# A change to a kernel

A Trainium2 kernel in raw Bass. Each change is traced through the code before it is run; then its result is given, and at the end why.

## The inputs

From the reference program:

~~~python
D_MODEL = 1024
BATCH = 1
SEQ = 512
DEPTH = 2
DEC_BATCH = 8
DEC_SEQ = 16
PAST_LEN = 256
CHUNK = 64
N_EVEN = (DEPTH + 1) // 2
N_ODD = DEPTH // 2
RMS_EPS = 1e-6
LN_EPS = 1e-5
CONF_DIM = 512
CONF_WIDTH = 31
SSD_HEADS = 8
SSD_HEAD_DIM = 64
SSD_DIM = SSD_HEADS * SSD_HEAD_DIM
SSD_STATE = 128
SSD_GROUPS = 2
SSD_CONV = 4
SSD_XBC = SSD_DIM + 2 * SSD_GROUPS * SSD_STATE
SSD_CHUNK = CHUNK
EV_PROJ = 2 * CONF_DIM + SSD_DIM + SSD_XBC + SSD_HEADS
EV_MIX = CONF_DIM + SSD_DIM
SC_DIM = 512
SC_WIDTH = 3
FOX_HEADS = 8
FOX_HEAD_DIM = 64
FOX_DIM = FOX_HEADS * FOX_HEAD_DIM
Q_BLOCK = 128
OD_PROJ = 3 * SC_DIM + 3 * FOX_DIM + FOX_HEADS
OD_MIX = SC_DIM + FOX_DIM
MEM_TOKENS = 256
MEM_HEADS = 4
MEM_HEAD_DIM = 128
MEM_DIM = MEM_HEADS * MEM_HEAD_DIM
FFN_DIM = -(-8 * D_MODEL // (3 * 256)) * 256
kernel_name = 'hybrid_stream_encoder_step'
~~~

The reference program's inputs, by name, type and shape:

~~~text
x_prompt: float32 [1, 512, 1024]
x_sample: float32 [8, 16, 1024]
state_conf_conv: float32 [1, 8, 30, 512]
state_ssd_conv: float32 [1, 8, 3, 1024]
state_ssd: float32 [1, 8, 8, 64, 128]
state_sconv: float32 [1, 8, 2, 512]
cache_fox_k: float32 [1, 8, 256, 8, 64]
cache_fox_v: float32 [1, 8, 256, 8, 64]
cache_fox_logf: float32 [1, 8, 256, 8]
cache_mem_k: float32 [2, 8, 256, 4, 128]
cache_mem_v: float32 [2, 8, 256, 4, 128]
mem_prompt: float32 [1, 256, 1024]
norm_mix_g: float32 [2, 1024]
norm_cross_g: float32 [2, 1024]
norm_mem_g: float32 [2, 1024]
norm_ffn_g: float32 [2, 1024]
ev_w_in: float32 [1, 1024, 2568]
ev_w_out: float32 [1, 1024, 1024]
conf_dw_w: float32 [1, 31, 512]
conf_dw_b: float32 [1, 512]
conf_ln_g: float32 [1, 512]
conf_ln_b: float32 [1, 512]
ssd_conv_w: float32 [1, 4, 1024]
ssd_conv_b: float32 [1, 1024]
ssd_dt_bias: float32 [1, 8]
ssd_a_log: float32 [1, 8]
ssd_d: float32 [1, 8]
ssd_norm_g: float32 [1, 512]
od_w_in: float32 [1, 1024, 3080]
od_w_out: float32 [1, 1024, 1024]
sconv_w: float32 [1, 3, 512]
fox_q_norm_g: float32 [1, 64]
fox_k_norm_g: float32 [1, 64]
fox_f_bias: float32 [1, 8]
xa_wq: float32 [2, 1024, 512]
xa_wk: float32 [2, 1024, 512]
xa_wv: float32 [2, 1024, 512]
xa_wo: float32 [2, 512, 1024]
xa_q_norm_g: float32 [2, 128]
xa_k_norm_g: float32 [2, 128]
ffn_w1: float32 [2, 1024, 2816]
ffn_w3: float32 [2, 1024, 2816]
ffn_w2: float32 [2, 2816, 1024]
~~~

## The kernel

This version passes the check below. Parts that the changes do not touch are left out, as marked.

~~~python
from contextlib import ExitStack
import numpy as np
import concourse.bass as bass
from concourse import mybir
F32 = mybir.dt.float32
F32R = mybir.dt.float32r
BF16 = mybir.dt.bfloat16
ALU = mybir.AluOpType
ACT = mybir.ActivationFunctionType
AX_X = mybir.AxisListType.X
P = 128
D = 1024
KD = D // P
SEQ, REQ, STEP = 512, 8, 16
NS = REQ * STEP
T = SEQ + NS
# ... lines 17 to 21 left out
CONF, CW = 512, 31
XBC, XW = 1024, 4
SC, SW = 512, 3
NH = 8
HD = 64
MH, MT = 4, 256
CPROMPT, CREQ = CW - 1 + SEQ, CW - 1 + STEP
CONF_ROW = CPROMPT + REQ * CREQ
XPROMPT, XREQ = XW - 1 + SEQ, XW - 1 + STEP
XBC_ROW = XPROMPT + REQ * XREQ
SPROMPT, SREQ = SW - 1 + SEQ, SW - 1 + STEP
SC_ROW = SPROMPT + REQ * SREQ
NCH = T // P
NSEG = SEQ // P + REQ
KALL = PAST + STEP
NEG = -1e30
RING = 4
WCH = 2048
LAYERS = 2
# ... lines 41 to 44 left out
for _n, _w in (("ident", P), ("ones", P), ("half", P), ("identb", P // 2), ("cmaskb", P // 2), ("lmaskb", P // 2),
               ("smaskb", P // 2), ("selb", 2 * P), ("hotb", NH), ("d8", NH), ("nd16", P), ("odd", 2),
               ("r16", P), ("m16", STEP)):
# ... lines 48 to 64 stand in the diff
TILE0 = {k: v[0] for k, v in TILE.items() if k != "_"}
APPLIED, NORM, _a, _m = {}, [], 0, 0
for _n, _c in ([("mem", 16), ("mix0", 8)] + [(f"mk{l}.{j}", 0) for l in range(2) for j in range(4)]
# ... lines 68 to 71 left out
    _a, _m = _a + _c, _m + (_c == 0)
# ... lines 73 to 84 stand in the diff
    CHUNKS.extend(("w_" + name, i, width, ends(i)) for i in range(count))
def _pairs(tile):
    return lambda i: TILE0[tile] + 2 * i + 2
def _cross_ffn(l):
    _chunks("q" + l, 2, WCH, _pairs("q" + l))
    _chunks("wo" + l, 4, 4 * 256, _pairs("wo" + l))
    for half in "ab":
        for name in ("up" + l + half, "down" + l + half):
            PIECE0[name] = PIECE0["_"]
# ... lines 94 to 105 stand in the diff
for _n, _c in (("cgu", 4), ("gb", 2), ("fqk", 4)):
    PIECE0[_n] = PIECE0["_"]
    PIECE0["_"] += 2 * _c
# ... lines 109 to 114 stand in the diff
    FOX.insert(_at, ("run", _p, 0))
# ... lines 116 to 123 left out
NX = 10
SCALE_X = 128 ** -0.5
QUARTERS = [(e, hp) for e in range(2) for hp in range(2)]
def build(nc, dram):
    ctx = ExitStack()
    with ctx:
        def sb(name, shape):
            return ctx.enter_context(nc.sbuf_tensor(name, shape, F32))
        def sem(name):
            return ctx.enter_context(nc.semaphore(name))
        const = sb("const", [P, CONST["_"]])
        par = sb("par", [P, PAR["_"]])
        def cst(name, rows=P):
            o, n = CONST[name]
            return const[0:rows, o:o + n]
        def cstb(name, rows=P):
            return cst(name, rows).bitcast(BF16)
        def pr(name, i=0, rows=P):
            o = PAR[name][0] + i
            return par[0:rows, o:o + 1]
# ... lines 144 to 146 left out
        sq = work[:, 0:2, :]
        rstd = sb("rstd", [P, 2, T])
        tmp = work[:, 2:4, :]
        mkT = sb("mkT", [P, LAYERS, MH, MT])
        mv = sb("mv", [P, LAYERS, 2, 512])
        small = sb("small", [P, 8])
        hot = ctx.enter_context(nc.sbuf_tensor("hot", [P, 2 * NH + 1 + P], F32R))
        csb = ctx.enter_context(nc.sbuf_tensor("cs_parts", [P, T], BF16))
        stats = sb("stats", [P, 2, 8])
        csend = sb("csend", [NH, NSEG])
        cdiag = sb("cdiag", [NH, NSEG, NH])
        decay = sb("decay", [P, NSEG, NH])
        toks = sb("toks", [P, 2, NCH, NH])
# ... lines 160 to 193 left out
        aglu = r(4, CONF_ROW)
        xbcp = r(KD, XBC_ROW)
        scan_room = r.at
        zs = r(4, T)
        memx = arena[:, scan_room:scan_room + KD * MT].rearrange("p (k m) -> p k m", k=KD)
        acc = r(4, T)
        xbcc = r(KD, T)
        xbcc_at = r.at - KD * T
        memh = arena[:, xbcc_at:xbcc_at + LAYERS * KD * MT].rearrange("p (l k m) -> p l k m", l=LAYERS, k=KD)
        hT = r(512)
# ... lines 204 to 209 stand in the diff
        Pm = [r(NH, P)]
# ... lines 211 to 224 left out
        cgu = front[:, CGU_AT:HS1_AT].rearrange("p (j s) -> p j s", j=4)
        r = Region(HS1_AT - KD * T + 2 * KD * T + 4 * KD * P)
# ... lines 227 to 233 stand in the diff
        kc = [r(2, 4, PAST)]
# ... lines 235 to 249 left out
        wf = work[:, :, :].rearrange("p a b -> p (a b)")
# ... lines 251 to 256 left out
        G = [ctx.enter_context(nc.psum_tensor(f"G{i}", [P, 1024], F32)) for i in range(2)]
        S = ctx.enter_context(nc.psum_tensor("S", [P, 2, 512], F32))
        Q = ctx.enter_context(nc.psum_tensor("Q", [P, 2, 512], F32))
        QF = Q[:, :, :].rearrange("p a b -> p (a b)")
# ... lines 261 to 270 left out
        ones_in, const_in, par_in, mem_in, pads_in = map(
            sem, ("ones_in", "const_in", "par_in", "mem_in", "pads_in"))
        x_in = [sem(f"x_in{i}") for i in range(KD // 2)]
        chunk_in = [sem(f"chunk_in{i}") for i in range(RING)]
        tile_done = sem("tile_done")
        read = [sem(f"read{i}") for i in range(2)]
# ... lines 277 to 280 left out
        sq_ready, sq_used = sem("sq_ready"), sem("sq_used")
        added = sem("added")
        stat_read, rstd_ready = sem("stat_read"), sem("rstd_ready")
        applied = sem("applied")
# ... lines 285 to 291 stand in the diff
            sem, ("scan_x", "scan_b", "scan_l", "scan_e", "scan_y", "scan_s", "scan_run"))
        btok_ready, lm_ready, ee_ready, run_off = map(sem, ("btok_ready", "lm_ready", "ee_ready", "run_off"))
# ... lines 294 to 304 left out
        values_in = [sem(f"values_in{i}") for i in range(2)]
        xcache_in = [sem(f"xcache_in{i}") for i in range(4)]
        sc_out = sem("sc_out")
        sc_in, flog_in, f_abs, f_log, f_ready, gbc = map(
            sem, ("sc_in", "flog_in", "f_abs", "f_log", "f_ready", "gbc"))
        block = ctx.enter_context(nc.Block())
        CONV_OUTS = 8 + 16
        SCAN_OUTS = CONV_OUTS + 2 + 2
        ODD_OUTS = SCAN_OUTS + 3
        def tile_wait(eng, n):
            eng.wait_ge(tile_done, n + 1)
        def read_wait(eng, n):
            eng.wait_ge(read[n % 2], n // 2 + 1)
# ... lines 318 to 383 left out
        @block.gpsimd
        def _(pool):
            stores = [0]
            def store(dst, src):
                pool.dma_start(dst, src).then_inc(outs, 16)
                stores[0] += 1
            def stores_landed():
                pool.wait_ge(outs, 16 * stores[0])
            pool.wait_ge(x_in[-1], 16)
            for j in range(4):
                pool.dma_start(aglu[:, j, CPROMPT:].rearrange("p (r t) -> p r t", r=REQ)[:, :, 0:CW - 1],
                               dram["conf_state"][:, j]).then_inc(pads_in, 16)
# ... lines 396 to 422 stand in the diff
            read_wait(pool, TILE0["mv1"] + 1)
            store(dram["o_mv"], mv[:, :, :, :])
            pool.wait_ge(state_ready, NCH - 1)
# ... lines 426 to 449 left out
            tile_wait(pool, TILE0["fv"] + NCH - 1)
# ... lines 451 to 471 left out
            tile_wait(pool, TILE0["fqk"] + 7)
# ... lines 473 to 503 left out
        def _(pe):
            nsq, nready, nstat = [0], [0], [0]
            nS, nQ = [0, 0], [0, 0]
            def mm(out, lhsT, rhs, start, stop, **kw):
                return nc.tensor.matmul(out, lhsT, rhs, start=start, stop=stop, **kw)
            def chunk(c):
                pe.wait_ge(chunk_in[c % RING], 16 * (c // RING + 1))
                return c % RING
# ... lines 512 to 518 stand in the diff
                    if normed is not None:
                        pe.wait_ge(applied, normed + k)
                    w = ring[:, wslot, k * cols + col:k * cols + col + P]
                    first, last = k == 0, k == KT - 1
# ... lines 523 to 528 stand in the diff
                    begin(n, before)
# ... lines 530 to 542 left out
            def rows(buf):
                return lambda k: buf[:, k, :]
# ... lines 545 to 567 left out
            def projections(name, tiles, KT, rhs, cols=256, after=None, norm=None):
                normed = APPLIED[norm] - KD + 1 if norm else None
                for n in range(tiles):
                    if n % 2 == 0:
                        s = chunk(CHUNK[name] + n // 2)
                    project(TILE0[name] + n, s, n % 2 * P, KT, rhs, cols=cols, normed=None if n else normed)
                    if after:
                        after(n)
            def residual_stat(norms):
                pe.wait_ge(added, SUM_ADDS * (norms + 1))
# ... lines 578 to 594 stand in the diff
                    mm(out[:, 0:256], lhs(k), ring[:, sa, k * 256:(k + 1) * 256], k == 0, k == KD - 1,
                       skip_group_check=True)
                    m = mm(out[:, 256:512], lhs(k), ring[:, sc, k * 256:(k + 1) * 256], False, k == KD - 1,
                           skip_group_check=True)
# ... lines 599 to 626 stand in the diff
            pe.wait_ge(de_ready, 1)
# ... lines 628 to 639 stand in the diff
                fr = slice(c * P, (c + 1) * P)
# ... lines 641 to 706 left out
            def run_states(step):
# ... lines 708 to 711 left out
                for gr in range(2):
                    for i in range(2):
                        rows = slice(64 * (step // 2) + 32 * i, 64 * (step // 2) + 32 * i + 32)
                        m = mm(S[:, i, gr * 256:(gr + 1) * 256], brun[rows, step % 2, gr * P:(gr + 1) * P],
                               xdte[RUN % 2][rows, gr * 256:(gr + 1) * 256], True, True)
# ... lines 717 to 724 stand in the diff
                    scan_ahead(c + 1)
# ... lines 726 to 754 left out
            for i in range(2, 8):
                if i % 2 == 0:
                    s = chunk(CHUNK["evout"] + i // 2)
                project(n + i, s, i % 2 * P, KD, rows(h))
# ... lines 759 to 765 stand in the diff
                pe.wait_ge(stat_read, nstat[0])
# ... lines 767 to 830 left out
# ... lines 831 to 837 stand in the diff
# ... lines 838 to 844 left out
                    def down(j, i=0, before=None):
                        n, p = t0 + j, i * 4 + (p0 + 2 * j)
                        split_product(n, 0, p, KS, gs, before=before, stop=False)
                        read_wait(pe, t0 - 1)
                        split_product(n, 1, p + 1, HALF - KS, gs, start=KS)
                    with pe.Fori(0, KD // 2) as i:
# ... lines 851 to 862 stand in the diff
# ... lines 863 to 981 left out
        def _(act):
            nsq, nsum, nstat, nself = [0], [0], [0], [0]
            def A(*a, **k):
                return nc.scalar.activation(*a, **k)
            def own(ins):
                ins.then_inc(act_self, 1)
                nself[0] += 1
                act.wait_ge(act_self, nself[0])
            def square(src, width=T):
                if nsq[0] >= 2:
                    act.wait_ge(sq_used, SUMMED[nsq[0] - 2])
                A(sq[:, nsq[0] % 2, 0:width], src, ACT.Square).then_inc(sq_ready, 1)
                nsq[0] += 1
            def sums(tiles):
                nsum[0] += tiles
                act.wait_ge(sq_used, nsum[0])
                m = nstat[0]
                if m >= 2:
                    by_pool, count = NORM[m - 2]
                    act.wait_ge(mk_applied if by_pool else applied, count)
                nstat[0] += 1
                return rstd[:, m % 2, :]
            def inv_std(tiles, scale, eps=0, width=T):
                r = sums(tiles)[:, 0:width]
                A(r, QF[:, 0:width], ACT.Ln, scale=scale, bias=small[:, eps:eps + 1]).then_inc(stat_read, 1)
                act.wait_ge(stat_read, nstat[0])
                A(r, r, ACT.Exp, scale=-0.5).then_inc(rstd_ready, 1)
            def log_exp_table():
                nc.scalar.preload_act_table_set("natural_log_exp_and_others")
            def residual_inv_std(tiles):
                inv_std(tiles, 1.0 / D)
            def evacuate(dst, n, func=ACT.Copy, width=T, out=G):
                tile_wait(act, n)
                A(dst, out[n % 2][:, 0:width], func).then_inc(read[n % 2], 1)
# ... lines 1016 to 1025 left out
            def high_part(name, u, s, done, count, i=0):
# ... lines 1027 to 1029 left out
                act.wait_ge(done, count)
# ... lines 1031 to 1037 stand in the diff
                    act.wait_ge(added, SUM_ADDS * norms + max(1, j - 2))
                    A(sq[:, nsq[0] % 2, :], x[:, j, :], ACT.Square).then_inc(sq_ready, 1)
                    nsq[0] += 1
            def residual_squares(norms, name, after=None):
                for j in range(KD):
                    residual_square(norms, TILE0[name] + j, j)
                    if after:
                        after(j)
                residual_inv_std(2)
# ... lines 1047 to 1049 left out
            for k in range(KD):
                square(memx[:, k, :], MT)
# ... lines 1052 to 1109 stand in the diff
            def chunk_squares(c):
                fr = slice(c * P, (c + 1) * P)
                act.wait_ge(gated, c + 1)
                A(work[:, :, fr], h[:, 4:8, fr], ACT.Square).then_inc(gn_squared, 1)
# ... lines 1114 to 1143 left out
            def cross_and_ffn(l):
# ... lines 1145 to 1163 left out
                for it in range(NX + 2):
                    if it < NX:
# ... lines 1166 to 1172 stand in the diff
                    A(hs[:, 0, k, :], raw_tile(k), ACT.Copy).then_inc(h_hi, 1)
# ... lines 1174 to 1177 left out
                for half in "ab":
# ... lines 1179 to 1194 left out
                    for j in range(KD):
                        nxt = (down, j + 1) if j < KD - 1 else (f"up{l}b", 0)
                        if j < KD - 1 or half == "a":
# ... lines 1198 to 1205 stand in the diff
                act.wait_ge(applied, APPLIED["mix1"] - KD + k + 1)
                A(hs1[:, 0, k, :], h[:, k, :], ACT.Copy).then_inc(h1_hi, 1)
            t0 = TILE0["cgu"]
            def high_part1(q):
                if q < len(PIECES1):
                    high_part(*PIECES1[q], tile_done, t0 + max(0, q - 1))
# ... lines 1212 to 1222 stand in the diff
                evacuate(tmp[:, j % 2, :], t0 + 2 * j, out=GF)
# ... lines 1224 to 1247 left out
            for it in range(NFOX + 2):
                if it < NFOX:
# ... lines 1250 to 1256 stand in the diff
            v = nc.vector
            nself, nnorm, nadd = [0], [0], [0]
            def own(ins):
                ins.then_inc(dve_self, 1)
                nself[0] += 1
                dve.wait_ge(dve_self, nself[0])
# ... lines 1263 to 1280 left out
            def add_square(name, j):
                if j < 2:
                    return
                m = nnorm[0]
# ... lines 1285 to 1291 stand in the diff
                    v.tensor_tensor(total, total, sq[:, (j - 1) % 2, :], ALU.add).then_inc(added, 1)
                nadd[0] += 1
# ... lines 1294 to 1306 left out
            norm([(memh[:, l, k, :], memx[:, k, :]) for l in range(2) for k in range(KD)],
# ... lines 1308 to 1313 stand in the diff
                n = TILE0["dt"]
                tile_wait(dve, n)
                v.tensor_scalar(dtb[:, 1, :], G[n % 2][0:NH, 0:T], pr("dtb", 0, NH), None, ALU.add)\
                    .then_inc(read[n % 2], 1)
                read_wait(dve, n)
                v.scalar_tensor_tensor(out=dtb[:, 2, :], in0=dtb[:, 1, :], scalar=-1.0, in1=dtb[:, 1, :],
                                       op0=ALU.mult, op1=ALU.max).then_inc(dt_abs, 1)
            def subtract_mean():
                m = nnorm[0]
                dve.wait_ge(rstd_ready, m + 1)
                for k in range(4):
                    v.tensor_tensor(acc[:, k, :], acc[:, k, :], rstd[:, m % 2, :], ALU.subtract)\
                        .then_inc(applied, 1)
                nnorm[0] += 1
            taps_done = [0]
            def conv_taps(count):
                for at in range(taps_done[0], taps_done[0] + count):
# ... lines 1331 to 1336 left out
                    else:
                        dve.wait_ge(conv, at - 1)
                        ins = v.scalar_tensor_tensor(out=out, in0=src, scalar=tap, in1=out,
# ... lines 1340 to 1344 left out
            for j in range(4):
# ... lines 1346 to 1349 left out
                v.tensor_tensor(a, tmp[:, j % 2, 0:SEQ], G[(n + 1) % 2][:, 0:SEQ], ALU.mult)
# ... lines 1351 to 1363 stand in the diff
                for w in range(XW):
                    for i in range(2):
                        src = padded(xbcp, j, 0, XPROMPT, XREQ, w)[i]
                        if w == 0:
                            ins = v.tensor_scalar(out[i], src, pr("xw", j * XW), pr("xb", j), ALU.mult, ALU.add)
                        else:
                            dve.wait_ge(xconv, done - 1)
                            ins = v.scalar_tensor_tensor(out=out[i], in0=src, scalar=pr("xw", j * XW + w),
# ... lines 1372 to 1417 stand in the diff
            four = lambda ap: ap.rearrange("p (j l) -> p j l", j=4)
            def scan_inputs(c):
# ... lines 1420 to 1427 left out
                for gr in range(2):
                    dve.wait_ge(lm_ready, 2 * c + gr + 1)
                    ins = v.tensor_tensor(Pm[b][:, 4 * gr:4 * gr + 4, :], Lm[:, 4 * gr:4 * gr + 4, :],
# ... lines 1431 to 1457 left out
                ins = v.tensor_scalar(skip[:, j, :], cst("ident"), pr("dskip", j), None, ALU.mult)
# ... lines 1459 to 1597 left out
            v.tensor_scalar(fl, G[n % 2][0:NH, 0:T], pr("fb", 0, NH), None, ALU.add).then_inc(read[n % 2], 1)
# ... lines 1599 to 1736 left out
def _weights(w, width=256):
# ... lines 1738 to 1762 left out
    hot = rows8 == eight
# ... lines 1764 to 1774 left out
    par = np.zeros((P, PAR["_"]), f32)
# ... lines 1776 to 1849 left out
    dram = {k[3:]: nc.dram_tensor(k, v.shape, F32, kind="ExternalInput").ap() for k, v in arrays.items()}
    for k, s in out_shapes.items():
        dram[k] = nc.dram_tensor(k, s, F32, kind="ExternalOutput").ap()
# ... lines 1853 to 1859 left out
    fv = r["o_fv"].transpose(1, 0, 2).reshape(T, NH, HD)
# ... lines 1861 to 1874 left out
~~~

## The check

Each version is built for the chip and then run in the instruction-level simulator with its race detector on. The run must end, and the outputs must be finite and agree with the reference within bounds. A version can fail by a data race, a semaphore race, a deadlock, NaN or inf, wrong values, a read of memory that it has not written, or a refusal by the build. The simulator fills memory that was never written with NaN and refuses most reads of bytes that still belong to an earlier tile.

## Change 1, to the kernel above

~~~diff
--- before.py
+++ after.py
@@ -48,17 +48,17 @@
     _place(CONST, _n, _w)
 EARLY = 2 * P
 PAR = {}
-for _n, _w in (("mix0", KD), ("mix1", KD), ("cross0", KD), ("cross1", KD), ("mem0", KD), ("mem1", KD),
+for _n, _w in (("wdt", KD * NH), ("wf", KD * NH), ("mix0", KD), ("mix1", KD), ("cross0", KD), ("cross1", KD), ("mem0", KD), ("mem1", KD),
                ("ffn0", KD), ("ffn1", KD), ("cw", 4 * CW), ("cb", 4), ("lng", 4), ("lnb", 4),
                ("xw", KD * XW), ("xb", KD), ("gn", 4), ("sw", 4 * SW), ("fq", 1), ("fk", 1),
                ("xq0", 1), ("xq1", 1), ("xk0", 1), ("xk1", 1), ("dskip", 4),
-               ("dtb", 1), ("alog", 1), ("fb", 1), ("wdt", KD * NH), ("wf", KD * NH)):
+               ("dtb", 1), ("alog", 1), ("fb", 1)):
     _place(PAR, _n, _w)
 TILE = {}
-for _n, _c in (("mk0", 4), ("mv0", 2), ("mk1", 4), ("mv1", 2), ("glu", 8), ("xbc", 8), ("dt", 1), ("z", 4),
-               ("tok", 2), ("evout", 8),
+for _n, _c in (("mk0", 4), ("mv0", 2), ("glu", 8), ("dtp", 1), ("mk1", 4), ("dt", 1), ("mv1", 2), ("xbc", 8),
+               ("za", 2), ("tok", 1), ("zb", 2), ("evout", 8),
                ("q0", 4), ("xo0", 10), ("xt0", 2), ("wo0", 8), ("up0a", KH), ("down0a", 8), ("up0b", KH), ("down0b", 8),
-               ("f", 1), ("fv", NCH), ("cgu", 8), ("gb", 4), ("fqk", 8),
+               ("fp", 1), ("fv", NCH), ("f", 1), ("cgu", 8), ("gb", 4), ("fqk", 8),
                ("odout", 8),
                ("q1", 4), ("xo1", 10), ("xt1", 2), ("wo1", 8), ("up1a", KH), ("down1a", 8), ("up1b", KH), ("down1b", 8)):
     _place(TILE, _n, _c)
@@ -73,12 +73,12 @@
     APPLIED[_n] = _a
     NORM.append((_c == 0, _m if _c == 0 else _a))
 SUMMED, _s = [], 0
-for _squares, _sums in ([(8, 8)] * 2 + [(1, 1)] * 8 + [(0, 4), (4, 4), (0, 2), (0, 2), (8, 2)] + [(1, 1)] * 4
+for _squares, _sums in ([(8, 8), (8, 2)] + [(1, 1)] * 8 + [(0, 1), (4, 1), (0, 2), (0, 2), (8, 2)] + [(1, 1)] * 4
                         + [(8, 2)] * 2 + [(1, 1)] * 8 + [(8, 2)] + [(1, 1)] * 4 + [(8, 2)]):
     SUMMED += [_s + max(1, k + 1 - _squares + _sums) for k in range(_squares)]
     _s += _sums
 SUM_ADDS = KD - 2
-SQUARE0 = {"evout": 28, "wo0": 40, "down0b": 48, "odout": 64, "wo1": 76}
+SQUARE0 = {"x": 8, "evout": 28, "wo0": 40, "down0b": 48, "odout": 64, "wo1": 76}
 CHUNKS, CHUNK, PIECE0 = [], {}, {"_": 0}
 def _chunks(name, count, width, ends):
     CHUNK[name] = len(CHUNKS)
@@ -94,12 +94,14 @@
             count, width = (HALF, WCH) if name[0] == "u" else (KD, HALF * P)
             PIECE0["_"] += 2 * count
             _chunks(name, count, width, lambda i: -(PIECE0[name] + 2 * i + 2))
-for _l in "01":
-    _chunks("mk" + _l, 2, WCH, _pairs("mk" + _l))
-    _chunks("mv" + _l, 2, WCH, lambda i, t="mv" + _l: TILE0[t] + 2)
+def _memory(l):
+    _chunks("mk" + l, 2, WCH, _pairs("mk" + l))
+    _chunks("mv" + l, 2, WCH, lambda i: TILE0["mv" + l] + 2)
+_memory("0")
 _chunks("glu", 4, WCH, _pairs("glu"))
+_memory("1")
 _chunks("xbc", 4, WCH, _pairs("xbc"))
-_chunks("z", 2, WCH, _pairs("z"))
+_chunks("z", 2, WCH, lambda i: TILE0["z" + "ab"[i]] + 2)
 _chunks("evout", 4, WCH, _pairs("evout"))
 _cross_ffn("0")
 _chunks("fv", 2, WCH, lambda i: TILE0["fv"] + NCH)
@@ -109,6 +111,10 @@
     _chunks(_n, _c, WCH, lambda i, p=PIECE0[_n]: -(p + 2 * i + 2))
 _chunks("odout", 4, WCH, _pairs("odout"))
 _cross_ffn("1")
+def xbc_tile(j):
+    return TILE0["xbc"] + j
+def z_tile(j):
+    return TILE0["z" + "ab"[j // 2]] + j % 2
 FQK = [0, 4, 1, 5, 2, 6, 3, 7]
 FOX = [("prompt", j, qt) for j in range(NH // 2) for qt in range(4)]
 for _p, _at in enumerate((6, 10, 14, 17)):
@@ -204,6 +210,7 @@
         xdt, xdte, btok = [r(512)], [r(512)], [r(256)]
         dt_rows = r(4, T)
         dtb = dt_rows[0:NH]
+        dt_parts = dt_rows[:, 3, :]
         r = Region()
         h0T = r(REQ, 512)
         Lm = r(NH, P)
@@ -227,7 +234,8 @@
         fqk = r(8, T)
         fv = r(NCH, 512)
         fl = r(T, rows=NH)
-        fx = r(T, rows=NH)
+        f_parts = r(T)
+        fx = f_parts[0:NH]
         fcp = mv[0:NH, 0, 0, :]
         split_end = HS1_AT + KD * T + 4 * KD * P
         r = Region(HS1_AT - KD * T)
@@ -285,7 +293,7 @@
         mk_applied, pool_self = sem("mk_applied"), sem("pool_self")
         small_ready, outs = sem("small_ready"), sem("outs")
         conv, xconv, xbc_done = sem("conv"), sem("xconv"), sem("xbc_done")
-        mixed = sem("mixed")
+        mixed, conv_added, h_free = map(sem, ("mixed", "conv_added", "h_free"))
         dt_abs, dt_log, cs_ready, de_ready = map(sem, ("dt_abs", "dt_log", "cs_ready", "de_ready"))
         state_in, gated, gn_squared = map(sem, ("state_in", "gated", "gn_squared"))
         scan_x, scan_b, scan_l, scan_e, scan_y, scan_s, scan_run = map(
@@ -396,27 +404,32 @@
             for j in range(KD):
                 pool.dma_start(xbcp[:, j, XPROMPT:].rearrange("p (r t) -> p r t", r=REQ)[:, :, 0:XW - 1],
                                dram["xbc_state"][:, j]).then_inc(pads_in, 16)
-            for i in range(LAYERS * MH):
-                key = mkT[:, i // MH, i % MH, :]
-                pool.wait_ge(rstd_ready, i + 3)
-                nc.gpsimd.tensor_tensor(key, key, rstd[:, i % 2, 0:MT], ALU.mult).then_inc(pool_self, 1)
-                pool.wait_ge(pool_self, i + 1)
-                nc.gpsimd.tensor_scalar(key, key, pr(f"xk{i // MH}"), 1.0, ALU.mult, ALU.mult)\
-                    .then_inc(mk_applied, 1)
+            def memory_keys(l):
+                for i in range(l * MH, (l + 1) * MH):
+                    key = mkT[:, l, i % MH, :]
+                    pool.wait_ge(rstd_ready, i + 3)
+                    nc.gpsimd.tensor_tensor(key, key, rstd[:, i % 2, 0:MT], ALU.mult).then_inc(pool_self, 1)
+                    pool.wait_ge(pool_self, i + 1)
+                    nc.gpsimd.tensor_scalar(key, key, pr(f"xk{l}"), 1.0, ALU.mult, ALU.mult)\
+                        .then_inc(mk_applied, 1)
+            memory_keys(0)
             pool.wait_ge(pads_in, 16 * 12)
             for j in range(4):
                 read_wait(pool, TILE0["glu"] + 2 * j + 1)
                 store(dram["o_conf_p"][:, j], aglu[:, j, SEQ:SEQ + CW - 1])
                 store(dram["o_conf_s"][:, j], aglu[:, j, CPROMPT:].rearrange(
                     "p (r t) -> p r t", r=REQ)[:, :, STEP:])
+            memory_keys(1)
             for j in range(KD):
-                read_wait(pool, TILE0["xbc"] + j)
+                if j == 6:
+                    pool.wait_ge(outs, 16 * (8 + 2))
+                    pool.wait_ge(conv, 8 * CW)
+                    pool.wait_ge(xbc_done, 1)
+                    pool.dma_start(h0T, dram["ssd_state"]).then_inc(state_in, 16)
+                read_wait(pool, xbc_tile(j))
                 store(dram["o_xbc_p"][:, j], xbcp[:, j, SEQ:SEQ + XW - 1])
                 store(dram["o_xbc_s"][:, j], xbcp[:, j, XPROMPT:].rearrange(
                     "p (r t) -> p r t", r=REQ)[:, :, STEP:])
-            stores_landed()
-            pool.wait_ge(xbc_done, KD)
-            pool.dma_start(h0T, dram["ssd_state"]).then_inc(state_in, 16)
             pool.wait_ge(mk_applied, LAYERS * MH)
             store(dram["o_mk"], mkT[:, :, :, :])
             read_wait(pool, TILE0["mv1"])
@@ -512,7 +525,7 @@
             def begin(n, before=None):
                 pe.wait_ge(read[n % 2], n // 2 if before is None else before)
                 return G[n % 2]
-            def project(n, wslot, col, KT, rhs, cols=256, width=T, normed=None):
+            def project(n, wslot, col, KT, rhs, cols=256, width=T, normed=None, halfway=None):
                 out = begin(n)
                 wide = min(512, width)
                 for k in range(KT):
@@ -523,6 +536,8 @@
                     m = mm(out[:, 0:wide], w, rhs(k)[:, 0:wide], first, last)
                     if width > 512:
                         m = mm(out[:, 512:width], w, rhs(k)[:, 512:width], first, last)
+                    if halfway is not None and k == KT // 2 - 1:
+                        m.then_inc(halfway, 1)
                 m.then_inc(tile_done, 1)
             def split_product(n, slot, p, KT, rhs, weights=ws, before=None, normed=None, start=0, stop=True):
                 if start == 0:
@@ -578,17 +593,23 @@
                 nready[0] += KD - 1
                 stat(0, 2, ones, src=rstd[:, nstat[0] % 2, :])
                 stat(1, 2, ones)
-            def narrow(name, wname, normed=None):
-                out = begin(TILE0[name])
+            def narrow(n, wname, normed=None):
+                out = begin(n)
                 pe.wait_ge(par_in, 16)
-                o = PAR[wname][0]
                 for k in range(KD):
                     if normed is not None:
                         pe.wait_ge(applied, normed + k)
-                    w = par[:, o + k * NH:o + (k + 1) * NH]
-                    mm(out[0:NH, 0:512], w, h[:, k, 0:512], k == 0, k == KD - 1)
-                    m = mm(out[0:NH, 512:T], w, h[:, k, 512:T], k == 0, k == KD - 1)
+                    q, o = k % 4, PAR[wname][0] + k * NH
+                    rows, w = slice(32 * q, 32 * q + 32), par[:, o:o + 32]
+                    mm(out[rows, 0:512], w, h[:, k, 0:512], k < 4, k >= 4, tile_position=(0, 32 * q))
+                    m = mm(out[rows, 512:T], w, h[:, k, 512:T], k < 4, k >= 4, tile_position=(0, 32 * q))
                 m.then_inc(tile_done, 1)
+            def narrow_sum(n, n_parts, parts):
+                out = begin(n)
+                read_wait(pe, n_parts)
+                pe.wait_ge(const_in, 16)
+                mm(out[0:NH, 0:512], cst("d8"), parts[:, 0:512], True, True)
+                mm(out[0:NH, 512:T], cst("d8"), parts[:, 512:T], True, True).then_inc(tile_done, 1)
             def frame_major(n, lhs, sa, sc):
                 out = begin(n)
                 for k in range(KD):
@@ -599,28 +620,37 @@
                 m.then_inc(tile_done, 1)
             for k in range(KD):
                 stat(k, KD, ones, MT)
-            for l in range(LAYERS):
+            def memory_keys(l):
                 for n in range(4):
                     if n % 2 == 0:
                         s = chunk(CHUNK[f"mk{l}"] + n // 2)
-                    project(TILE0[f"mk{l}"] + n, s, n % 2 * P, KD, lambda k, l=l: memh[:, l, k, :], width=MT,
+                    project(TILE0[f"mk{l}"] + n, s, n % 2 * P, KD, lambda k: memh[:, l, k, :], width=MT,
                             normed=APPLIED["mem"] - (2 - l) * KD + 1 if n == 0 else None)
                     if l == 0 and n == 1:
-                        for k in range(KD):
-                            stat(k, KD, ones)
+                        residual_stat(0)
                     if n:
                         stat(0, 1, ones, MT)
                 stat(0, 1, ones, MT)
+            def memory_values(l):
                 sa, sc = chunk(CHUNK[f"mv{l}"]), chunk(CHUNK[f"mv{l}"] + 1)
                 for m2 in range(2):
                     frame_major(TILE0[f"mv{l}"] + m2, lambda k: memh[:, l, k, m2 * P:(m2 + 1) * P], sa, sc)
+            def conv_stat(adds):
+                pe.wait_ge(conv_added, adds)
+                stat(0, 1, ones, src=rstd[:, nstat[0] % 2, :])
+            memory_keys(0)
+            memory_values(0)
             projections("glu", 8, KD, rows(h), norm="mix0")
-            projections("xbc", 8, KD, rows(h))
-            narrow("dt", "wdt")
-            pe.wait_ge(conv, 8 * CW)
-            for k in range(4):
-                stat(k, 4, ones, src=acc[:, k, :])
-            projections("z", 4, KD, rows(h), after=lambda n: n == 2 and [stat(k, 4, ones) for k in range(4)])
+            narrow(TILE0["dtp"], "wdt")
+            memory_keys(1)
+            narrow_sum(TILE0["dt"], TILE0["dtp"], dt_parts)
+            memory_values(1)
+            projections("xbc", 8, KD, rows(h), after=lambda n: n == 5 and conv_stat(3))
+            s = chunk(CHUNK["z"])
+            for n in range(2):
+                project(z_tile(n), s, n % 2 * P, KD, rows(h))
+            nready[0] += 4
+            conv_stat(6)
             n = TILE0["tok"]
             out = begin(n)
             pe.wait_ge(const_in, 16)
@@ -628,12 +658,12 @@
             for v in range(2):
                 for c in range(NCH):
                     at = (v * NCH + c) * NH
-                    m = nc.tensor.transpose(out[:, at:at + NH], dtb[:, 1 + v, c * P:(c + 1) * P],
-                                            ident[0:NH, 0:NH])
-            m.then_inc(tile_done, 1)
-            out = begin(n + 1)
-            mm(out[:, 0:NSEG * NH], ones[0:NH, :], cdiag[:, :, :].rearrange("p a b -> p (a b)"), True, True)\
+                    nc.tensor.transpose(out[:, at:at + NH], dtb[:, 1 + v, c * P:(c + 1) * P], ident[0:NH, 0:NH])
+            mm(out[:, 512:512 + NSEG * NH], ones[0:NH, :], cdiag[:, :, :].rearrange("p a b -> p (a b)"), True, True)\
                 .then_inc(tile_done, 1)
+            s = chunk(CHUNK["z"] + 1)
+            for n in range(2, 4):
+                project(z_tile(n), s, n % 2 * P, KD, rows(h), halfway=h_free if n == 3 else None)
             RUN, CSK = NCH - 1, 64 + NH
             hotb, selb = cstb("hotb", CSK), cstb("selb", CSK)
             def scan_ahead(c):
@@ -717,8 +747,8 @@
                 m.then_inc(run_state, 1)
             pe.wait_ge(stat_read, nstat[0])
             pe.wait_ge(xbc_done, KD)
-            read_wait(pe, TILE0["tok"])
-            read_wait(pe, TILE0["tok"] + 1)
+            read_wait(pe, z_tile(2))
+            read_wait(pe, z_tile(3))
             scan_ahead(0)
             for c in range(NCH):
                 if c + 1 < NCH:
@@ -759,7 +789,7 @@
                 if i < 6:
                     run_states(i - 2)
             def cross_and_ffn(l):
-                residual_stat(3 * l)
+                residual_stat(3 * l + 1)
                 projections(f"q{l}", 4, KD, rows(h), norm=f"cross{l}", after=lambda n: n and stat(0, 1, ones))
                 stat(0, 1, ones)
                 pe.wait_ge(applied, APPLIED[f"q{l}.3"])
@@ -831,7 +861,7 @@
                 read_wait(pe, TILE0[f"xt{l}"])
                 read_wait(pe, TILE0[f"xt{l}"] + 1)
                 projections(f"wo{l}", 8, 4, rows(xo))
-                residual_stat(3 * l + 1)
+                residual_stat(3 * l + 2)
                 for half in "ab":
                     t0, p0 = TILE0[f"up{l}{half}"], PIECE0[f"up{l}{half}"]
                     first = APPLIED[f"ffn{l}"] - KD + 1 if half == "a" else None
@@ -851,12 +881,13 @@
                         for j in range(2):
                             down(j, i, before=i + (t0 + j) // 2)
                 if l == 0:
-                    residual_stat(2)
+                    residual_stat(3)
             cross_and_ffn(0)
-            narrow("f", "wf", APPLIED["mix1"] - KD + 1)
+            narrow(TILE0["fp"], "wf", APPLIED["mix1"] - KD + 1)
             sa, sc = chunk(CHUNK["fv"]), chunk(CHUNK["fv"] + 1)
             for c in range(NCH):
                 frame_major(TILE0["fv"] + c, lambda k: h[:, k, c * P:(c + 1) * P], sa, sc)
+            narrow_sum(TILE0["f"], TILE0["fp"], f_parts)
             pe.wait_ge(h1_split, KD)
             t0, p0 = TILE0["cgu"], PIECE0["cgu"]
             with pe.Fori(0, 6) as i:
@@ -1031,7 +1062,8 @@
                 src, hi, _ = piece(name, u, s)
                 A(hi, src, ACT.Copy).then_inc(high, 1)
             def residual_square(norms, n, j):
-                read_wait(act, n)
+                if n is not None:
+                    read_wait(act, n)
                 if j < 2:
                     square(x[:, j, :])
                 else:
@@ -1052,58 +1084,79 @@
             inv_std(KD, 1.0 / D, width=MT)
             for k in range(KD):
                 act.wait_ge(x_in[k // 2], 16)
-                square(x[:, k, :])
-            residual_inv_std(KD)
-            for l in range(LAYERS):
+                residual_square(0, None, k)
+            residual_inv_std(2)
+            def memory(l):
                 head_norms(lambda j: mkT[:, l, j, :], TILE0[f"mk{l}"], 4, 1.0 / P, MT)
                 for m2 in range(2):
                     evacuate(mv[:, l, m2, :], TILE0[f"mv{l}"] + m2, width=512)
+            memory(0)
             t0 = TILE0["glu"]
             for j in range(4):
                 if j >= 2:
                     read_wait(act, t0 + 2 * (j - 2) + 1)
                 evacuate(tmp[:, j % 2, :], t0 + 2 * j, ACT.Sigmoid)
             act.wait_ge(par_in, 16)
-            for j in range(KD):
-                n = TILE0["xbc"] + j
+            evacuate(dt_parts, TILE0["dtp"])
+            log_exp_table()
+            memory(1)
+            def xbc_rows(j):
+                n = xbc_tile(j)
                 tile_wait(act, n)
                 a, b = padded(xbcp, j, XW - 1, XPROMPT, XREQ, XW - 1)
                 A(a, G[n % 2][:, 0:SEQ], ACT.Copy)
                 A(b, runs(G[n % 2][:, SEQ:T]), ACT.Copy).then_inc(read[n % 2], 1)
-            act.wait_ge(applied, APPLIED["mem"])
-            for j in range(KD):
+            def xbc_silu(j):
                 act.wait_ge(xconv, 2 * XW * (j + 1))
                 A(xbcc[:, j, :], tmp[:, j % 2, :], ACT.Silu).then_inc(xbc_done, 1)
-                if j == 1:
-                    r = sums(4)
-                    A(r, QF[:, 0:T], ACT.Copy).then_inc(stat_read, 1)
-                    act.wait_ge(stat_read, nstat[0])
-                    A(r, r, ACT.Copy, scale=1.0 / CONF).then_inc(rstd_ready, 1)
-                if j == 3:
-                    evacuate(zs[:, 0, :], TILE0["z"], ACT.Silu)
-                    log_exp_table()
-                    act.wait_ge(dt_abs, 1)
-                    own(A(dtb[:, 2, :], dtb[:, 2, :], ACT.Exp, scale=-1.0))
-                    A(small[0:NH, 3:4], pr("alog", 0, NH), ACT.Exp)
-                    A(dtb[:, 2, :], dtb[:, 2, :], ACT.Ln, bias=small[0:NH, 2:3]).then_inc(dt_log, 1)
-                if j == 5:
-                    evacuate(zs[:, 1, :], TILE0["z"] + 1, ACT.Silu)
+            def z_gate(j):
+                evacuate(zs[:, j, :], z_tile(j), ACT.Silu)
+            act.wait_ge(dt_abs, 1)
+            own(A(dtb[:, 2, :], dtb[:, 2, :], ACT.Exp, scale=-1.0))
+            A(small[0:NH, 3:4], pr("alog", 0, NH), ACT.Exp)
+            A(dtb[:, 2, :], dtb[:, 2, :], ACT.Ln, bias=small[0:NH, 2:3]).then_inc(dt_log, 1)
+            act.wait_ge(applied, APPLIED["mem"])
+            for j in range(6):
+                xbc_rows(j)
+            for j in range(2):
+                xbc_silu(j)
+            r = sums(1)
+            A(r, QF[:, 0:T], ACT.Copy).then_inc(stat_read, 1)
+            act.wait_ge(stat_read, nstat[0])
+            A(r, r, ACT.Copy, scale=1.0 / CONF).then_inc(rstd_ready, 1)
+            xbc_silu(2)
+            xbc_rows(6)
             act.wait_ge(applied, APPLIED["mean"])
             for k in range(4):
-                square(acc[:, k, :])
-            for j in range(2, 4):
-                evacuate(zs[:, j, :], TILE0["z"] + j, ACT.Silu)
+                if k < 2:
+                    square(acc[:, k, :])
+                else:
+                    act.wait_ge(conv_added, 3 + 1)
+                    A(sq[:, nsq[0] % 2, :], acc[:, k, :], ACT.Square).then_inc(sq_ready, 1)
+                    nsq[0] += 1
+            xbc_silu(3)
+            xbc_rows(7)
+            z_gate(0)
+            xbc_silu(4)
+            z_gate(1)
+            xbc_silu(5)
             log_exp_table()
-            inv_std(4, 1.0 / CONF, eps=1)
             act.wait_ge(cs_ready, 1)
             A(dtb[:, 2, :], dtb[:, 2, :], ACT.Exp, scale=-1.0).then_inc(de_ready, 1)
-            n = TILE0["tok"] + 1
+            inv_std(1, 1.0 / CONF, eps=1)
+            n = TILE0["tok"]
             tile_wait(act, n)
-            A(decay[:, :, :].rearrange("p a b -> p (a b)"), G[n % 2][:, 0:NSEG * NH], ACT.Exp)\
+            A(toks[:, :, :, :].rearrange("p a b c -> p (a b c)"), G[n % 2][:, 0:2 * NCH * NH], ACT.Copy)
+            A(decay[:, :, :].rearrange("p a b -> p (a b)"), G[n % 2][:, 512:512 + NSEG * NH], ACT.Exp)\
                 .then_inc(read[n % 2], 1)
-            act.wait_ge(applied, APPLIED["var"])
+            for j in range(6, KD):
+                xbc_silu(j)
+            z_gate(2)
+            act.wait_ge(h_free, 1)
             for k in range(4):
+                act.wait_ge(applied, APPLIED["var"] - 3 + k)
                 A(h[:, k, :], acc[:, k, :], ACT.Silu, scale=pr("lng", k), bias=pr("lnb", k)).then_inc(mixed, 1)
+            z_gate(3)
             log_exp_table()
             act.wait_ge(outs, 16 * CONV_OUTS)
             RUN = NCH - 1
@@ -1166,7 +1219,7 @@
                         exps(it)
                     if it >= 2:
                         turned(it - 2)
-                residual_squares(3 * l + 1, f"wo{l}", lambda j: j == 5 and [
+                residual_squares(3 * l + 2, f"wo{l}", lambda j: j == 5 and [
                     high_part(f"up{l}a", 0, s, tile_done, TILE0[f"wo{l}"] + 1) for s in range(2)])
                 for k in range(KD):
                     act.wait_ge(h_raw, KD * l + k + 1)
@@ -1198,8 +1251,8 @@
                             high_part(*nxt, 0, half_used, KD * (2 * l + (half == "b")) + j + 1)
                             high_part(*nxt, 1, tile_done, TILE0[down] + j + 1)
                         if l == 0 and half == "b":
-                            residual_square(2, TILE0[down] + j, j)
-            residual_squares(0, "evout")
+                            residual_square(3, TILE0[down] + j, j)
+            residual_squares(1, "evout")
             cross_and_ffn(0)
             residual_inv_std(2)
             for k in range(KD):
@@ -1212,11 +1265,12 @@
             for q in range(2):
                 name, u, s = PIECES1[q]
                 high_part(name, u, s, tile_done, TILE0["down0b"] + KD)
+            evacuate(f_parts, TILE0["fp"])
+            for c in range(NCH):
+                evacuate(fv[:, c, :], TILE0["fv"] + c, width=512)
             act.wait_ge(f_abs, 1)
             own(A(fx, fx, ACT.Exp, scale=-1.0))
             A(fx, fx, ACT.Ln, bias=small[0:NH, 2:3]).then_inc(f_log, 1)
-            for c in range(NCH):
-                evacuate(fv[:, c, :], TILE0["fv"] + c, width=512)
             for j in range(4):
                 if j >= 2:
                     read_wait(act, t0 + 2 * (j - 2) + 1)
@@ -1250,7 +1304,7 @@
                     fox_exps(it)
                 if it >= 2:
                     fox_turned(it - 2)
-            residual_squares(3, "odout")
+            residual_squares(4, "odout")
             cross_and_ffn(1)
         @block.vector
         def _(dve):
@@ -1285,7 +1339,8 @@
                 total = rstd[:, m % 2, :]
                 dve.wait_ge(sq_ready, SQUARE0[name] + j)
                 if j == 2:
-                    dve.wait_ge(applied, NORM[m - 2][1])
+                    if m >= 2:
+                        dve.wait_ge(applied, NORM[m - 2][1])
                     v.tensor_tensor(total, sq[:, 0, :], sq[:, 1, :], ALU.add).then_inc(added, 1)
                 else:
                     dve.wait_ge(added, nadd[0])
@@ -1308,6 +1363,8 @@
                  lambda i: pr(f"mem{i // KD}", i % KD), MT)
             for i in range(KD // 2):
                 dve.wait_ge(x_in[i], 16)
+            for j in range(KD):
+                add_square("x", j)
             norm_x("mix0")
             nnorm[0] += 8
             def step_sizes():
@@ -1351,13 +1408,57 @@
                 v.tensor_tensor(b, runs(tmp[:, j % 2, SEQ:T]), runs(G[(n + 1) % 2][:, SEQ:T]), ALU.mult)\
                     .then_inc(read[(n + 1) % 2], 1)
                 read_wait(dve, n + 1)
-                conv_taps(36 if j < 3 else 8 * CW - 3 * 36)
+                conv_taps(32 if j < 3 else 44)
+            step_sizes()
+            conv_taps(8 * CW - taps_done[0])
+            def conv_sum(first, ready, part):
+                m = nnorm[0]
+                total = rstd[:, m % 2, :]
+                dve.wait_ge(mk_applied, NORM[m - 2][1])
+                for k in range(1, 4):
+                    ready(k)
+                    if k > 1:
+                        dve.wait_ge(conv_added, first + k - 1)
+                    v.tensor_tensor(total, part(0) if k == 1 else total, part(k), ALU.add).then_inc(conv_added, 1)
+            conv_sum(0, lambda k: dve.wait_ge(conv, 8 * CW), lambda k: acc[:, k, :])
+            one = cst("ones", NH)[:, 0:1]
+            def decay_sums():
+                dve.wait_ge(ones_in, 16)
+                dve.wait_ge(const_in, 16)
+                v.tensor_copy(hot[:, 0:NH], cst("d8"))
+                v.tensor_scalar(hot[:, NH:2 * NH], cst("d8"), -1.0, None, ALU.mult)
+                v.tensor_copy(hot[:, 2 * NH:2 * NH + 1], cst("ones")[:, 0:1])
+                v.tensor_copy(hot[:, 2 * NH + 1:2 * NH + 1 + P], cst("nd16"))
+                dve.wait_ge(dt_log, 1)
+                own(v.scalar_tensor_tensor(out=dtb[:, 1, :], in0=dtb[:, 1, :], scalar=0.0, in1=dtb[:, 2, :],
+                                           op0=ALU.max, op1=ALU.add))
+                own(v.tensor_scalar(dtb[:, 0, :], dtb[:, 1, :], small[0:NH, 3:4], -1.0, ALU.mult, ALU.mult))
+                segments = [(c * P, P) for c in range(4)] + [(SEQ + q * STEP, STEP) for q in range(REQ)]
+                for at, w in segments:
+                    ins = v.tensor_tensor_scan(out=dtb[:, 3, at:at + w], data0=one.broadcast_to([NH, w]), data1=dtb[:, 0, at:at + w],
+                                               initial=0.0, op0=ALU.mult, op1=ALU.add)
+                own(ins)
+                own(v.tensor_copy(csb[0:NH, :], dtb[:, 3, :]))
+                own(v.tensor_tensor(dt_rows[32:32 + NH, 0, :], dtb[:, 3, :], csb[0:NH, :], ALU.subtract))
+                own(v.tensor_copy(csb[32:32 + NH, :], dt_rows[32:32 + NH, 0, :]))
+                v.tensor_tensor(csb[64:64 + NH, :], dt_rows[32:32 + NH, 0, :], csb[32:32 + NH, :], ALU.subtract)
+                v.tensor_copy(csend[:, 0:4], dtb[:, 3, P - 1:SEQ:P])
+                own(v.tensor_copy(csend[:, 4:NSEG], dtb[:, 3, SEQ + STEP - 1:T:STEP]))
+                v.tensor_tensor(cdiag[:, :, :], csend[:, :].unsqueeze(2).broadcast_to([NH, NSEG, NH]),
+                                cst("d8", NH).unsqueeze(1).broadcast_to([NH, NSEG, NH]), ALU.mult)
+                for at, w, s0, ns in ((0, P, 0, 4), (SEQ, STEP, 4, REQ)):
+                    seg = lambda row: dtb[:, row, at:at + w * ns].rearrange("p (s t) -> p s t", s=ns)
+                    ins = v.tensor_tensor(seg(2), seg(3), csend[:, s0:s0 + ns].unsqueeze(2).broadcast_to([NH, ns, w]),
+                                          ALU.subtract)
+                ins.then_inc(cs_ready, 1)
             done = 0
             for j in range(KD):
+                if j == 3:
+                    subtract_mean()
                 if j == 4:
-                    step_sizes()
-                    subtract_mean()
-                read_wait(dve, TILE0["xbc"] + j)
+                    decay_sums()
+                    conv_sum(3, lambda k: dve.wait_ge(sq_ready, 24 + k + 1), lambda k: sq[:, k % 2, :])
+                read_wait(dve, xbc_tile(j))
                 if j >= 2:
                     dve.wait_ge(xbc_done, j - 1)
                 out = (tmp[:, j % 2, 0:SEQ], runs(tmp[:, j % 2, SEQ:T]))
@@ -1372,46 +1473,12 @@
                                                          in1=out[i], op0=ALU.mult, op1=ALU.add)
                         ins.then_inc(xconv, 1)
                         done += 1
-            dve.wait_ge(ones_in, 16)
-            dve.wait_ge(const_in, 16)
-            v.tensor_copy(hot[:, 0:NH], cst("d8"))
-            v.tensor_scalar(hot[:, NH:2 * NH], cst("d8"), -1.0, None, ALU.mult)
-            v.tensor_copy(hot[:, 2 * NH:2 * NH + 1], cst("ones")[:, 0:1])
-            v.tensor_copy(hot[:, 2 * NH + 1:2 * NH + 1 + P], cst("nd16"))
-            dve.wait_ge(dt_log, 1)
-            own(v.scalar_tensor_tensor(out=dtb[:, 1, :], in0=dtb[:, 1, :], scalar=0.0, in1=dtb[:, 2, :],
-                                       op0=ALU.max, op1=ALU.add))
-            own(v.tensor_scalar(dtb[:, 0, :], dtb[:, 1, :], small[0:NH, 3:4], -1.0, ALU.mult, ALU.mult))
-            segments = [(c * P, P) for c in range(4)] + [(SEQ + q * STEP, STEP) for q in range(REQ)]
-            one = cst("ones", NH)[:, 0:1]
-            for at, w in segments:
-                ins = v.tensor_tensor_scan(out=dtb[:, 3, at:at + w], data0=one.broadcast_to([NH, w]), data1=dtb[:, 0, at:at + w],
-                                           initial=0.0, op0=ALU.mult, op1=ALU.add)
-            own(ins)
-            own(v.tensor_copy(csb[0:NH, :], dtb[:, 3, :]))
-            own(v.tensor_tensor(dt_rows[32:32 + NH, 0, :], dtb[:, 3, :], csb[0:NH, :], ALU.subtract))
-            own(v.tensor_copy(csb[32:32 + NH, :], dt_rows[32:32 + NH, 0, :]))
-            v.tensor_tensor(csb[64:64 + NH, :], dt_rows[32:32 + NH, 0, :], csb[32:32 + NH, :], ALU.subtract)
-            v.tensor_copy(csend[:, 0:4], dtb[:, 3, P - 1:SEQ:P])
-            own(v.tensor_copy(csend[:, 4:NSEG], dtb[:, 3, SEQ + STEP - 1:T:STEP]))
-            v.tensor_tensor(cdiag[:, :, :], csend[:, :].unsqueeze(2).broadcast_to([NH, NSEG, NH]),
-                            cst("d8", NH).unsqueeze(1).broadcast_to([NH, NSEG, NH]), ALU.mult)
-            for at, w, s0, ns in ((0, P, 0, 4), (SEQ, STEP, 4, REQ)):
-                seg = lambda row: dtb[:, row, at:at + w * ns].rearrange("p (s t) -> p s t", s=ns)
-                ins = v.tensor_tensor(seg(2), seg(3), csend[:, s0:s0 + ns].unsqueeze(2).broadcast_to([NH, ns, w]),
-                                      ALU.subtract)
-            ins.then_inc(cs_ready, 1)
-            n = TILE0["tok"]
-            tile_wait(dve, n)
-            v.tensor_copy(toks[:, :, :, :].rearrange("p a b c -> p (a b c)"), G[n % 2][:, 0:2 * NCH * NH])\
-                .then_inc(read[n % 2], 1)
             m = nnorm[0]
             dve.wait_ge(rstd_ready, m + 1)
             for k in range(4):
                 v.tensor_tensor(acc[:, k, :], acc[:, k, :], rstd[:, m % 2, :], ALU.mult).then_inc(applied, 1)
             nnorm[0] += 1
-            read_wait(dve, n)
-            read_wait(dve, n + 1)
+            read_wait(dve, TILE0["tok"])
             dve.wait_ge(outs, 16 * CONV_OUTS)
             RUN = NCH - 1
             heads = lambda ap: ap.rearrange("p (h d) -> p h d", d=HD)
~~~

### Trace

1. Hunks in order.
- PAR: wdt and wf move to the front.
- TILE and CHUNKS are reordered, with dtp, fp, za and zb new and tok now one tile.
- SUMMED, SQUARE0: x joins the added squares, and the conv norms use one sum each.
- dt_parts (row 3 of dt_rows) and f_parts take all partitions.
- New semaphores conv_added and h_free.
- Pool: memory_keys is split, `stores_landed()` goes, and the h0T load moves to j == 6.
- PE: `narrow` goes to four column tiles, `narrow_sum` and conv_stat are new, tok is merged, and `halfway` is added.
- ACT: xbc, z, dt and the conv squares are interleaved, and toks is copied here.
- DVE: x adds, conv_sum, and decay_sums moved into the xbc loop.

2. Tile numbers: mk0 0-3, mv0 4-5, glu 6-13, dtp 14, mk1 15-18, dt 19, mv1 20-21, xbc 22-29, za 30-31, tok 32, zb 33-34, evout 35. PE emits them in that order, and every tile has one reader increment. tok is now read only by ACT: the toks copy and then the decay Exp, which carries the increment. Decay sits at columns 512 to 607 (12 × 8 = 96), a different bank from the transposes. The numbering agrees.

3. `narrow`: does `par[:, o:o + 32]` leave the tensor? For wdt k = 7, o = 56 and the read ends at 88, inside wf. For wf k = 7, o = 120 and it ends at 152, inside the norm columns. par_in is awaited. Rows 8-31 of each quadrant receive finite surplus products. k = 0..3 start in four separate quadrants, and k = 4..7 accumulate in the same ones. The Trainium skill's PSUM page puts the zero region at bank × written quadrant, so no start clears another partial. Output partition 32q matches tile position (0, 32q).

4. `narrow_sum` contracts all 128 rows with d8. Its host definition is partly left out. The split in csb uses rows 0, 32 and 64, which suggests the right spacing. Row group 96 cannot be settled from the print. dt_parts is fully written by ACT before `read_wait(pe, n_parts)` passes. The scan that later overwrites row 3 waits dt_log, which follows dt tile 19 through dt_abs. That order holds.

5. x norm: mem has 8 squares, so x add j waits sq_ready ≥ 8 + j. j = 2 waits 10, covering squares 0 and 1; j = 3 waits 11, covering square 2; j = 7 waits 15, covering square 6. ACT's j = 2 waits added ≥ 1, j = 3 also 1, j = 7 waits 5. Norm index m = 1 uses rstd slot 1, which has no earlier user. The later base is 8 + 8 + 8 + 4 = 28, matching evout.

6. Conv mean: DVE nnorm is 1 + 1 + 8 = 10, slot 0, and conv_sum waits NORM[8] on mk_applied, the last owner of that slot. PE nstat is also 10. The variance uses slot 1 and NORM[9]. Its squares are numbers 25-28: DVE waits 26, 27, 28. ACT waits conv_added ≥ 4 before overwriting either sq slot, and add 4 has consumed both. No slot is overwritten early.

7. Is there a cycle around the mean? ACT evacuates xbc 0-5 and does silu 0 and 1. PE finishes tile 27 (xbc 5), then waits conv_added 3, which DVE gives before its xbc loop. ACT publishes the mean before silu 2. DVE subtracts at j = 3, after its j = 2 taps. At j = 4 decay_sums needs dt_log, issued before xbc_rows(0). ACT silu 3, row 7, z 0, silu 4, z 1 and silu 5 each have their producer. de_ready precedes inv_std(1), and PE's conv_stat(6) precedes its wait on de_ready. z_gate(2) reads tile 33. h_free comes from tile 34 at k = 3, whose begin needs tok read. No cycle is found.

8. Does ACT writing h[:, 0:4] meet z reads? Tile 34 has consumed k = 0..3 at h_free, and it is the last tile that reads those rows. PE matmuls complete in order, so earlier tiles are covered.

9. memh lies inside xbcc. The first silu needs xbc tile 22, behind mv1 tiles 20-21 on PE, so memh has been read by then. The columns that dt_rows covers are allocated beside the scan buffers, as before.

10. Now the h0T load. h0T is REQ × 512 = 4096 columns from the arena start. aglu has 4 × 910 = 3640 columns, and xbcp j = 0 occupies 3640-4306. The load therefore overwrites aglu and part of xbcp[0]. `pool.wait_ge(conv, 8 * CW)` and `pool.wait_ge(xbc_done, 1)` cover the DVE reads. What covers the first ten stores, eight of which read those bytes? `pool.wait_ge(outs, 16 * (8 + 2))`, i.e. outs ≥ 160.

11. Stores issued by then: 8 conv-state stores, plus two each for j = 0..5, so 8 + 12 = 20, all incrementing outs, possible maximum 320. No wait on outs stands between them. The Trainium skill's DMA page says a DMA's sixteen increments come from engines that finish independently, and that two DMAs in flight sharing a semaphore can satisfy a count before the earlier one has landed. Example: fourteen engines each post 11 increments (154), one posts 6 and one posts 0. The total is 160 with a first store still unfinished on the last engine. Increments of xbc stores j = 1..5 thus stand in for those of the first ten.

12. Could intervening waits force the first ten to finish? memory_keys(1) waits rstd_ready and pool_self; the loop waits read_wait. None depends on outs. They take time but give no ordering. The removed `stores_landed()` had waited for all 24 (384) before the load.

13. A second place follows from the same removal. ACT and DVE wait `outs` ≥ 16 × 24 = 384. Previously nothing beyond the 24 was issued until 384 had arrived. Now `store(dram["o_mk"], ...)` follows with only mk_applied, and o_mv with read waits on tiles 20 and 21, both long done. Up to 26 stores can be in flight, so 384 can be met by increments from o_mk or o_mv while an xbcp store is still reading. The scan buffers then overwrite those columns.

14. Odd layer: fp, fv, f give 127, 128-132, 133, so cgu moves from 133 to 134 and parity flips. The printed `down` arithmetic is generic. The cgu loop's body is left out, so this stays unsettled. fx is read after f_abs, and f_parts is written before `narrow_sum` reads it.

15. Weighing: the norms, tile counts and engine order close. The fault that remains is a partial count on outs shared by in-flight stores, met first at the h0T load and again at CONV_OUTS. It is an ambiguous wait, so a semaphore race is forecast, with a data race on aglu or xbcp as its consequence. The doubt is whether the detector treats stores of one Pool queue as completing in order; the unseen d8 rows and odd-layer loops add a little more.

Verdict before the run: it fails with a semaphore race (chance of passing: 36 in 100).

### Result

The version failed with a semaphore race.

~~~text
SemaphoreRace: Pool (I-457) waits for semaphore $140 outs >= 160, which can be met by Pool (I-410) (incremented it to 16), Pool (I-411) (incremented it to 32), Pool (I-413) (incremented it to 48), Pool (I-414) (incremented it to 64), Pool (I-416) (incremented it to 80), Pool (I-417) (incremented it to 96), Pool (I-419) (incremented it to 112), Pool (I-420) (incremented it to 128), Pool (I-438) (incremented it to 144), Pool (I-439) (incremented it to 160) and also by Pool (I-441) (incremented it to 176), Pool (I-442) (incremented it to 192), Pool (I-444) (incremented it to 208), Pool (I-445) (incremented it to 224), Pool (I-447) (incremented it to 240), Pool (I-448) (incremented it to 256), Pool (I-450) (incremented it to 272), Pool (I-451) (incremented it to 288), Pool (I-453) (incremented it to 304), Pool (I-454) (incremented it to 320): on hardware the wait may pass after either.
~~~

## Trying a fix

Steps 10 to 12 found it: I-457 is the `outs` wait for 160, I-410 to I-439 its ten stores, I-441 to I-454 the ten for j = 1 to 5. Step 13's 384 has the same slip. Each count needs its wait before Pool issues the next store.

~~~diff
--- before.py
+++ after.py
@@ -422,6 +422,7 @@
             memory_keys(1)
             for j in range(KD):
+                if j == 1:
+                    stores_landed()
                 if j == 6:
-                    pool.wait_ge(outs, 16 * (8 + 2))
                     pool.wait_ge(conv, 8 * CW)
                     pool.wait_ge(xbc_done, 1)
@@ -431,4 +432,5 @@
                 store(dram["o_xbc_s"][:, j], xbcp[:, j, XPROMPT:].rearrange(
                     "p (r t) -> p r t", r=REQ)[:, :, STEP:])
+            stores_landed()
             pool.wait_ge(mk_applied, LAYERS * MH)
             store(dram["o_mk"], mkT[:, :, :, :])
~~~

At j = 1 exactly ten stores are issued, so 160 means all ten landed, and the load at j == 6 follows in Pool order. After the loop 384 covers all 24 before `o_mk` can add to it, so the `CONV_OUTS` waits are exact. Neither wait depends on work behind it, so no cycle arises. The unseen rows of d8 and the left-out odd loops may still hide a second fault. Chance of passing: 66 in 100.

The patched version passed the check.

The pass shows that with the two added `stores_landed()` calls the reported race is gone and no deadlock follows; the patched version was not run on a chip. This is a cure: 160, and later 384, can only mean that every store issued so far has landed. It gives up the overlap of the first ten stores with those for j = 1 to 5. No run tested the second call alone, and no message named its fault.

## Why change 1 failed

The rule stands in the Trainium skill's DMA page: a DMA's engines finish independently, and two DMAs in flight on one semaphore can meet a count early. Among DMA increments, one that a wait does not count is safe only if it is ordered after the wait or after the increments counted. Before the change, `stores_landed()` gave that order for all 24 stores and for the later `CONV_OUTS` waits.

A chip can be harmed at step 13's wait: `outs` ≥ 384 can be met by increments from o_mk or o_mv while an xbcp store is still reading, and the scan buffers then overwrite those columns (not run).

The trace in hindsight. The forecast was right, and steps 10 and 11 decided it. The second fault of step 13 is closed in the patched version, where `stores_landed()` stands again before the store of o_mk; no message names that fault, so it was not shown by a run. The result settles the doubt of step 15 for this wait: the checker does not treat the increments of these Pool stores on one semaphore as landing in order. The patched version, which keeps the rest, clears in the simulator the `d8` rows of step 4 and the odd layer of step 14. Steps 4, 9, 10, 13 and 14 leaned on left-out layout, constants or loops.

To carry over. When a wait for every issued DMA is replaced by a wait for the first few, count all DMAs that can already have incremented that semaphore. If the total exceeds the target and the extra increments are ordered neither after the wait nor after the counted ones, wait before the next one is issued or give the subset its own semaphore. Check later waits on it that the removed wait kept exact.
